# A change to a kernel

A Trainium2 kernel in raw Bass. Each change is traced through the code before it is run; then its result is given, and at the end why.

## The inputs

From the reference program:

~~~python
D_MODEL = 2048
BATCH = 1
SEQ = 256
DEPTH = 1
GRID_W = 64
CTX_LEN = 256
EPS = 1e-6
RWKV_HEADS = 16
RWKV_HEAD = 64
RWKV_DIM = RWKV_HEADS * RWKV_HEAD
DECAY_LORA = 96
AAA_LORA = 96
GATE_LORA = 256
N_DIR = 2
DECAY_SCALE = math.exp(-0.5)
LNX_EPS = 64e-5
MLA_HEADS = 16
Q_LORA = 512
KV_LORA = 512
QK_NOPE = 128
QK_ROPE = 64
V_HEAD = 128
ROPE_THETA = 10000.0
ATTN_SCALE = (QK_NOPE + QK_ROPE) ** -0.5
Q_BLOCK = 128
D_FF = 5632
CONV_W = 3
N_BRANCH = 2
RWKV_IN = 3 * RWKV_DIM + N_DIR * DECAY_LORA + N_DIR * AAA_LORA + GATE_LORA
MLA_IN = Q_LORA + KV_LORA + QK_ROPE
GATE_IN = N_BRANCH * D_MODEL
D_IN = RWKV_IN + MLA_IN + GATE_IN
RWKV_SPLITS = [RWKV_DIM, 2 * RWKV_DIM, 3 * RWKV_DIM,
               3 * RWKV_DIM + N_DIR * DECAY_LORA,
               3 * RWKV_DIM + N_DIR * (DECAY_LORA + AAA_LORA)]
DEPTH_2 = 2
D_POOL = D_MODEL // 2
D_ATTN = D_MODEL // 2
D_MIX = D_POOL + D_ATTN
POOL_WINDOWS = (2, 4, 8, 16)
N_POOL_GROUPS = len(POOL_WINDOWS)
O_POOL_V = 0
def setup_inputs(seed=0):
    out = dict(first_inputs(seed))
    for name, value in second_inputs(seed + 1).items():
        if name != "x":
            out[name + "_2"] = value
    return out
def setup_inputs(seed=0):
    import zlib
    import numpy as np
    out = dict(_drawn_inputs(seed))
    spreads = {}
    factors = {'norm_mix_pre': 4.66,
     'norm_mix_post': 8.0,
     'norm_ffn_pre': 6.715,
     'norm_ffn_post': 8.0,
     'rwkv_k_k': 46.211,
     'rwkv_k_a': 6.018,
     'rwkv_lnx_w': 38.494,
     'rwkv_lnx_b': 37.079,
     'mla_q_norm': 8.0,
     'mla_kv_norm': 8.0,
     'gate_b': 8.0,
     'ffn_conv_b': 8.0,
     'norm_w_2': 4.159,
     'pool_scale_2': 6.495,
     'q_norm_w_2': 8.0,
     'k_norm_w_2': 8.0,
     'lambda_q1_2': 3.711,
     'lambda_k1_2': 23.709,
     'lambda_k2_2': 7.969,
     'subln_w_2': 42.324}
    for name, (base, spread) in spreads.items():
        noise = np.random.default_rng([zlib.crc32(name.encode()), seed]).standard_normal(out[name].shape)
        drawn = base * np.exp(spread * noise) if base else spread * noise
        out[name] = __import__('jax').numpy.asarray(drawn.astype(out[name].dtype))
    for name, factor in factors.items():
        out[name] = (out[name] * factor).astype(out[name].dtype)
    return out
~~~

## The kernel

This version passes the check below. Parts that the changes do not touch are left out, as marked.

~~~python
from contextlib import ExitStack
import numpy as np
import concourse.bass as bass
from concourse import mybir
F32 = mybir.dt.float32
F32R = mybir.dt.float32r
ACT = mybir.ActivationFunctionType
ALU = mybir.AluOpType
AX = mybir.AxisListType
P = 128
D = 2048
DC = D // P
TOK = 256
T2 = 2 * TOK
N = 512
EPS = 1e-6
RW = 1024
LORA = 96
# ... lines 19 to 30 left out
LA = 3
ADA_RAW = 3
ADA_HEAD = 8
HALF = D // 2
PHASES = [("ckv", 1, 16, 4, 3), ("kpe", 1, 16, 1, 0), ("cq", 1, 16, 4, 3), ("mla", 8, 8, 7, 7),
          ("kv", 4, 16, 4, 3), ("r", 2, 16, 4, 3), ("lora", 1, 16, 4, 3), ("gl", 1, 16, 2, 1),
# ... lines 37 to 41 left out
def _bases():
    chunk, block, done = {}, {}, {}
    c = b = d = 0
    for name, n, nc_, nb, nd in PHASES:
        chunk[name], block[name], done[name] = c, b, d
        c, b, d = c + n * nc_, b + n * nb, d + n * nd
# ... lines 48 to 58 stand in the diff
       ("subln", 2), ("lambda", 8)]
VOFF, _o = {}, 0
for _n, _w in VEC:
# ... lines 62 to 129 left out
def head_constants():
    c = np.zeros((P, HCOLS), np.float32)
    half, row = np.arange(P) // 64, np.arange(P) % 32
    for i, n in enumerate("qk"):
# ... lines 134 to 138 left out
def at(labels, label, it=0, base=0):
    return base + it * len(labels) + labels.index(label) + 1
class Own:
    def __init__(self, eng, sem):
        self.eng, self.sem, self.n = eng, sem, 0
# ... lines 144 to 147 left out
def build(nc, A, out):
    ctx = ExitStack()
    with ctx:
        def sem(name):
            return ctx.enter_context(nc.semaphore(name))
        SBUF0 = 16512
        def sb(name, shape, kb, dt=F32):
            return nc.alloc_sbuf_tensor_at(name, shape, dt, offset=SBUF0 + int(kb * 1024))
        psum = ctx.enter_context(nc.psum_tensor("psum", [P, 8, 512], F32))
        PS = [psum[:, i, :] for i in range(8)]
        raw = sb("raw", [P, RAW, 2, N], 0)
        whi = sb("whi", [P, HL, N], 16, F32R)
        wlo = sb("wlo", [P, HL, N], 24, F32R)
        ada_raw = [sb(f"ada_raw{i}", [P, 2, N], kb) for i, kb in enumerate((32, 36, 60.5))]
        red_raw = [sb(f"red_raw{i}", [P, HALF], 32 + 4 * i) for i in range(2)]
        ada_head = sb("ada_head", [P, 8, 2, N], 70 + 64)
# ... lines 164 to 176 left out
        D0 = 70
# ... lines 178 to 200 left out
        qraw = sb("qraw", [P, TOK], D0 + 116)
        qpad = [sb("qpad0", [P, 2, TOK], D0 + 117), sb("qpad1", [P, 2, TOK], 62.5)]
        prob = sb("prob", [P, 4, T2], D0 + 119)
# ... lines 204 to 209 stand in the diff
        junk_e = sb("junk_e", [P, 2, HALF], D0 + 125)
        cond_l = sb("cond_l", [P, 2, D], D0 + 121.75)
        junk_l = sb("junk_l", [P, 2, HALF], D0 + 113.75)
        wl = sb("wl", [P, 2, T2], D0 + 64)
        al = sb("al", [P, 2, T2], D0 + 68)
        gl = sb("gl", [P, 2, TOK], D0 + 72)
# ... lines 216 to 293 left out
        v2 = sb("v2", [P, 4, N], D0 + 112)
# ... lines 295 to 308 left out
        def C(name, a=0, b=None):
            w = dict(CONST)[name]
            return con[:, COFF[name] + a:COFF[name] + (w if b is None else b)]
# ... lines 312 to 324 left out
        w_used = sem("w_used")
        blk_done = sem("blk_done")
        blk_free = sem("blk_free")
        ada_in = [sem(f"ada_in{i}") for i in range(ADA_RAW)]
# ... lines 329 to 335 left out
        red_done = sem("red_done")
# ... lines 337 to 357 left out
        MLA_DVE = ["q", "nmx0", "nmx1", "pn0", "pn1", "nmx2", "nmx3", "pn2", "pn3", "o0", "o1"]
        MLA_ACT = ["exp0", "exp1", "exp2", "exp3", "pT0", "pT1", "pT2", "pT3"]
# ... lines 360 to 365 stand in the diff
        v_in = sem("v_in")
        rw_in2 = sem("rw_in2")
# ... lines 368 to 372 left out
        def scan_steps(*more):
            return [f"Z{d}{i}" for i in range(1, 7) for d in range(2)] + list(more)
# ... lines 375 to 426 left out
        def units_at(l, k, step):
            return [u for u, first in enumerate(STARTS[l]) if first + LAG[l][step] == k]
# ... lines 429 to 458 left out
        def like(buf, dst):
            return buf.rearrange("p (s t) -> p s t", t=TOK) if len(dst.shape) == 3 else buf
        rkv = nc.dram_tensor("rkv", (24, P, T2), F32, kind="Internal").ap()
# ... lines 462 to 466 left out
        def _(sp):
            def seg(view, c0, lc0, nch):
                for r in range(nch // 2):
                    lc = lc0 + 2 * r
                    src = view(r)
# ... lines 472 to 475 left out
                    sp.dma_start(raw[:, slot, :, 0:src.shape[2]], src).then_inc(raw_in[slot], 16)
            def cols(w, col, n=N, r0=0):
# ... lines 478 to 481 left out
            def ada_group(g):
                col = (g + 4) % ADA_HEAD * N
                for kh in range(8):
# ... lines 485 to 487 left out
                    sp.dma_start(ada_head[:, kh, :, :], A["w_ada"][256 * kh:256 * kh + 256, col:col + N].rearrange("(a p) n -> p a n", p=P)).then_inc(ada_hin[kh], 16)
            for g in range(4):
                ada_group(g)
            for r0, r1, g in ((0, 2, 4), (2, 4, 5), (4, 6, 6), (6, 8, 7)):
                seg(cols(w_in, MLA0 + 512, N, r0), C0["ckv"], 2 * r0, 2 * (r1 - r0))
# ... lines 493 to 496 left out
            with sp.Fori(0, 8) as it:
                cu, cq_ = sp.snap(it * N), sp.snap(it * 384)
                seg(cols(A["w_ukv"], cu), C0["mla"] + it * 8, 0, 4)
                seg(cols(A["w_uq"], cq_, 384), C0["mla"] + it * 8, 4, 4)
            with sp.Fori(0, 4) as it:
                col = sp.snap(it * N + RW)
                seg(cols(w_in, col), C0["kv"] + it * 16, 0, 16)
            with sp.Fori(0, 2) as it:
                col = sp.snap(it * N)
                seg(cols(w_in, col), C0["r"] + it * 16, 0, 16)
            seg(cols(w_in, 3 * RW), C0["lora"], 0, 16)
            seg(cols(w_in, 3 * RW + 4 * LORA, 256), C0["gl"], 0, 16)
            with sp.Fori(0, 8) as it:
                col = sp.snap(it * N + GATE0)
                seg(cols(w_in, col), C0["gate"] + it * 16, 0, 16)
            for name, w in (("rproj", "w_rwkv_proj"), ("mproj", "w_mla_proj"), ("wout", "w_out")):
                n = 8 if name == "rproj" else 16
                with sp.Fori(0, 4) as it:
                    col = sp.snap(it * N)
                    seg(cols(A[w], col), C0[name] + it * n, 0, n)
            def down(row0, row1, c0, lc0):
                for n in range(4):
                    seg(lambda r: A["w_down"][bass.ds((row0, row1)[r], 256), n * N:n * N + N].rearrange("(a p) n -> p a n", p=P),
# ... lines 520 to 522 left out
            with sp.Fori(0, 10) as it:
                c = C0["ffn"] + it * 48
                col, r0, r1 = sp.snap(it * N + N), sp.snap(it * N), sp.snap(it * N + 256)
# ... lines 526 to 528 left out
            down(10 * N, 10 * N + 256, C0["ffn1"], 0)
            for l in range(2):
                w = A["w_in_2"][l]
                def pairs(name, col0):
                    with sp.Fori(0, 2) as it:
                        col = sp.snap(it * N + col0)
                        seg(cols(w, col), C0[f"{name}{l}"] + it * 16, 0, 16)
                def heads(it):
                    for i, col in enumerate((2048, 3072, 4096)):
                        seg(cols(w, it * N + col), C0[f"qkv{'ab'[it]}{l}"], 16 * i, 16)
# ... lines 539 to 543 left out
                with sp.Fori(0, 4) as it:
                    col = sp.snap(it * N)
# ... lines 546 to 551 left out
        def _(pool):
            for i in range(4):
                pool.dma_start(xT[:, 4 * i:4 * i + 4, :], A["xT"][:, 4 * i:4 * i + 4, :]).then_inc(xT_in[i], 16)
            def reduce_in(n0, n1):
                for m in range(n0 // 2, n1 // 2):
                    if m >= 2:
                        pool.wait_ge(red_done, 2 * m - 2)
                    pool.dma_start(red_raw[m % 2][:, :], A["w_adaT"][m // 2 * P:m // 2 * P + P, m % 2 * HALF:m % 2 * HALF + HALF]).then_inc(red_in[m % 2], 16)
            def ada_half(w, col, it, j, kh):
                c = 8 * j + kh
                if not isinstance(it, int) or it > 0 or c >= ADA_RAW:
                    pool.wait_ge(ada_used, 24 * it + c - ADA_RAW + 1 + 8 * ADA_HEAD)
                if not isinstance(it, int):
                    pool.sem_inc(pool_gate, 1)
                pool.dma_start(ada_raw[c % ADA_RAW][:, :, :], A[w][256 * kh:256 * kh + 256, bass.ds(col, N)].rearrange("(a p) n -> p a n", p=P)).then_inc(ada_in[c % ADA_RAW], 16)
            pool.wait_ge(mla_dve, 8 * len(MLA_DVE))
            pool.dma_start(o_keep, oT[:, :, :]).then_inc(o_saved, 16)
            pool.dma_start(cond_e[:, :, :], A["cond"]).then_inc(cond_in, 16)
# ... lines 570 to 604 stand in the diff
            def lora_in(f0):
                pool.dma_start(lw2[0:LORA, 0:2, :], A["w2"][:, :, bass.ds(f0, P)]).then_inc(rw_in, 16)
                pool.dma_start(lw2[0:LORA, 2:4, :], A["a2"][:, :, bass.ds(f0, P)]).then_inc(rw_in, 16)
            def receptance_in(r0):
                pool.dma_start(r_t[:, :], rkv[bass.ds(r0, 1), :, TOK:T2].rearrange("o p t -> p (o t)")).then_inc(rw_in, 16)
            def values_in(v0):
                pool.dma_start(v_t[:, :], rkv[bass.ds(v0, 1), :, :].rearrange("o p t -> p (o t)")).then_inc(v_in, 16)
            keys_in(8, 0)
# ... lines 613 to 618 stand in the diff
                cols_ = [snap(it * 2 * N + ADA_HEAD * N), snap(it * 2 * N + ADA_HEAD * N + N), snap(it * N)]
                next_ = snap(it * 2 * N + ADA_HEAD * N + 2 * N)
                pool.wait_ge(rw_dve, it * len(RW_DVE) + len(FIRST_DVE))
                pool.sem_inc(pool_gate, 1)
                def group(j, *khs):
                    for kh in khs:
                        ada_half(("w_ada", "w_ada", "w_ada_2")[j], cols_[j], it, j, kh)
# ... lines 626 to 637 left out
                pool.sem_inc(pool_gate, 1)
                if not last:
                    values_in(v1)
                group(2, *range(3, 8))
                if not last:
                    for kh in range(ADA_RAW):
                        ada_half("w_ada", next_, it + 1, 0, kh)
# ... lines 645 to 655 left out
            pool.wait_ge(ada_used, 8 * (ADA_HEAD + 24))
            pool.wait_ge(w_used, C0["gate"] + 8)
            reduce_in(RED_EARLY, RED_EARLY + 4 + 2 * RED_GATE)
            pool.wait_ge(cond_in2, 16)
            pool.dma_start(oT[:, :, :], o_keep).then_inc(o_in, 16)
            reduce_in(RED_EARLY + 4 + 2 * RED_GATE, RED_EARLY + 7 * RED_GATE + 4)
# ... lines 662 to 665 left out
            reduce_in(RED_EARLY + 7 * RED_GATE + 4, RED_ALL)
            pool.wait_ge(u_lo, 44)
            pool.wait_ge(red_done, RED_ALL)
# ... lines 669 to 672 left out
            for l in range(2):
# ... lines 674 to 686 left out
                else:
                    for i in range(2):
                        pool.wait_ge(w_used, C0["out1"] + 16 * i)
# ... lines 690 to 692 left out
        def _(pe):
            def ada_mm(kh, src):
                for kk in range(2):
                    for nh in range(2):
                        t = 32 * (2 * kk + nh)
                        mm = pe.matmul(PS[4][t:t + 32, 0:256], sc[:, 2 * kh + kk, :], src[:, kk, nh * 256:nh * 256 + 256],
                                       start=(kh == 0), stop=(kh == 7), tile_position=(0, t))
                mm.then_inc(ada_used, 1)
            def ada_half(it, j, kh):
                c = 8 * j + kh
                pe.wait_ge(ada_in[c % ADA_RAW], it * 128 + (c // ADA_RAW + 1) * 16)
                if kh == 0:
                    pe.wait_ge(mod_ready, it * 3 + ADA_HEAD + j)
                ada_mm(kh, ada_raw[c % ADA_RAW])
            def ada_final(g, cond):
                pe.wait_ge(ada_out, g + 1)
                for m in range(4):
                    mm = pe.matmul(PS[4][:, 256 + 2 * m:258 + 2 * m], ada_sb[:, (m % 2) * P:(m % 2) * P + P],
                                   C("sel", 4 * cond + 2 * (m // 2), 4 * cond + 2 * (m // 2) + 2), start=True, stop=True)
                mm.then_inc(ada_fin, 1)
            def seg(c0, lc0, nch, b0, nblk, product, each=True, ready=None, between=None, parts=None, back=0):
                for k in range(nch):
# ... lines 715 to 720 left out
                    for m in range(nblk):
# ... lines 722 to 725 left out
                        pairs, dst, first = product(m, k, slot)
# ... lines 727 to 731 left out
                    mm.then_inc(w_used, 1)
                    if between:
                        between(k)
            def rows(xhi, xlo, T, bank=0):
                def product(m, k, slot):
                    wh, wl = whi[:, slot, m * P:m * P + P], wlo[:, slot, m * P:m * P + P]
# ... lines 738 to 742 left out
            def total(n, j, of, src, bank=5, squares=None):
# ... lines 744 to 747 left out
                pe.matmul(PS[bank][:, 0:src.shape[-1]], ones, src, start=(j == 0), stop=(j == of - 1)).then_inc(n_mm, 1)
# ... lines 749 to 764 left out
            def shifts(k):
                if k % 4 == 0 and k < 12:
                    head_group(5 + k // 4)
                if k % 4 == 1 and k < 12:
                    head_final(5 + k // 4)
# ... lines 770 to 776 left out
            seg(C0["ckv"], 0, 16, 0, 4, h2, each=False, ready=0, between=shifts)
            pe.wait_ge(mod_ready, ADA_HEAD)
# ... lines 779 to 782 left out
            def ukv(m, k, slot):
                if m < 2:
                    wh, wl = whi[:, slot, m * P:m * P + P], wlo[:, slot, m * P:m * P + P]
                    return [(wh, ckvhi[:, k, :]), (wh, ckvlo[:, k, :]), (wl, ckvhi[:, k, :])], PS[m][:, :], True
                t = m - 2
                wh, wl = whi[:, slot, 256:512], wlo[:, slot, 256:512]
                xh, xl = ckvhi[:, k, t * P:t * P + P], ckvlo[:, k, t * P:t * P + P]
                return [(xh, wh), (xh, wl), (xl, wh)], PS[2 + t // 2][:, (t % 2) * 256:(t % 2) * 256 + 256], t % 2 == 0
# ... lines 791 to 855 left out
            def first_free(m):
                pe.wait_ge(blk_free, B0["kv"] + min(m - 2, 0))
            seg(C0["kv"], 0, 16, B0["kv"], 4, h2, each=first_free, between=lambda k: attention(7, k))
            for it in range(1, 4):
                seg(C0["kv"] + it * 16, 0, 16, B0["kv"] + it * 4, 4, h2)
            for it in range(2):
                seg(C0["r"] + it * 16, 0, 16, B0["r"] + it * 4, 4, h1)
            def lora(m, k, slot):
                wh, wl_ = whi[:, slot, m * LORA:m * LORA + P], wlo[:, slot, m * LORA:m * LORA + P]
                return [(wh, hhi[:, :, k, :]), (wh, hlo[:, :, k, :]), (wl_, hhi[:, :, k, :])], PS[m][:, :], True
# ... lines 866 to 873 stand in the diff
            ch = lambda c: slice(c * CH, c * CH + CH)
            def key_norms(done, ready):
                ready()
# ... lines 877 to 879 left out
            def lora_rows(done, step, ready):
                ready()
                j = ("w0", "w1", "a0", "a1").index(step)
                done(pe.matmul(PS[5 + j % 2][:, :], lw2[0:LORA, j, :], (wl if j < 2 else al)[0:LORA, j % 2, :], start=True, stop=True), step)
# ... lines 884 to 889 left out
            def chunk_pairs(done, d):
# ... lines 891 to 894 left out
                done(mm, f"al{d}")
# ... lines 896 to 909 left out
            for it in range(8):
# ... lines 911 to 917 left out
                def ada(j, *khs):
                    for kh in khs:
                        ada_half(it, j, kh)
                def from_keys(d):
# ... lines 922 to 924 left out
                    for b in range(2):
                        for i, l in enumerate((b_s[d], k_s[d])):
# ... lines 927 to 930 left out
                def turn(src, label):
                    for b in range(4):
                        mm = pe.transpose(PS[7][:, blk(b)], src[:, blk(b)], ident)
# ... lines 934 to 1054 left out
                ada_final(it * 3 + ADA_HEAD, 0)
# ... lines 1056 to 1080 left out
                ada_final(it * 3 + ADA_HEAD + 1, 0)
                act_at("a1")
                done(pe.matmul(PS[6][:, 0:TOK], bones, bonus[:, :], start=True, stop=True), "bon")
                level_xy(1, 5)
# ... lines 1085 to 1090 stand in the diff
                solve(0)
                ada(2, 1)
                solve(1)
# ... lines 1094 to 1106 left out
                for i in range(1, 7):
# ... lines 1108 to 1116 left out
                    if i == 6:
                        ada_final(it * 3 + ADA_HEAD + 2, 1)
# ... lines 1119 to 1160 left out
            def down(c0, lc0, g, gate_b=None):
                pe.wait_ge(u_lo, g * 4 + 4)
                free = [False, gate_b is not None and (lambda m: pe.wait_ge(blk_free, gate_b + m + 1)),
# ... lines 1164 to 1311 left out
        def _(act):
            own = Own(act, act_own)
            def hi(c0, lcs, width=N):
                for lc in lcs:
                    c = c0 + lc
                    if lc % 2 == 0:
                        act.wait_ge(raw_in[(lc // 2) % RAW], 2 * c0 + 16 * (lc // 8 + 1))
                    if not isinstance(c, int) or c >= HL:
                        act.wait_ge(w_used, c - HL + 1)
                    act.activation(whi[:, lc % HL, 0:width], raw[:, (lc // 2) % RAW, lc % 2, 0:width], ACT.Copy).then_inc(w_hi, 1)
            def ada_take(g):
                act.wait_ge(ada_used, g * 8 + 8)
                act.activation(ada_sb[:, :], PS[4][:, 0:256], ACT.Copy).then_inc(ada_out, 1)
            def block_done(c_end, d0, m, nblk):
                if m < nblk - 1:
                    act.wait_ge(blk_done, d0 + m + 1)
                else:
                    act.wait_ge(w_used, c_end)
            na, nf, nt = [0], [0], [0]
            def square(n, j, src, dst):
                if j >= 2:
                    act.wait_ge(n_mm, M0[n] + j - 1)
                act.activation(dst, src, ACT.Square).then_inc(n_sq, 1)
            def root(n, dst, bank, width, steps=None):
                act.wait_ge(n_mm, M0[n + 1] if steps is None else M0[n] + steps)
                act.activation(dst, PS[bank][:, 0:dst.shape[-1]], ACT.Sqrt, bias=C("eps", 0, 1), scale=1.0 / width).then_inc(n_std, 1)
            def split(n, T, buf, dst):
                for k in range(n):
                    act.wait_ge(n_f32, nf[0] + 1)
                    act.activation(dst(k), like(buf[:, 1 + na[0] % 2, 0:T], dst(k)), ACT.Copy).then_inc(n_hi, 1)
                    na[0] += 1
                    nf[0] += 1
            def shifted_split(T, buf, shift, dst, after, width=N, then=None):
                for k in range(DC):
# ... lines 1346 to 1358 left out
                    act.activation(dst(k), like(f, dst(k)), ACT.Copy).then_inc(n_hi, 1)
# ... lines 1360 to 1384 left out
            for m in range(4):
                block_done(c + 16, D1["ckv"], m, 4)
                act.activation(ckv[:, m, :], PS[m][:, :], ACT.Copy).then_inc(blk_free, 1)
# ... lines 1388 to 1390 left out
            act.wait_ge(w_used, c + 16)
            act.activation(kpe[:, :], PS[4][:, :], ACT.Copy).then_inc(blk_free, 1)
# ... lines 1393 to 1402 left out
            for m in range(4):
                block_done(c + 16, D1["cq"], m, 4)
                act.activation(cq[:, m, :], PS[m][:, 0:TOK], ACT.Copy).then_inc(blk_free, 1)
# ... lines 1406 to 1414 left out
            def turned(a, u):
                act.wait_ge(mla_pe, at(MLA_PE, f"T{u}", a))
                act.activation((probT, probT2)[u // 2][:, :, (u % 2) * P:(u % 2) * P + P],
                               PS[6][:, :].rearrange("p (k q) -> p k q", q=P), ACT.Copy).then_inc(mla_act, 1)
            for it in range(8):
                c = C0["mla"] + it * 8
                d0 = D1["mla"] + it * 7
# ... lines 1422 to 1434 left out
                for m, dst in enumerate((k_sb[it % 2][:, 0, :], k_sb[it % 2][:, 1, :], v_sb[it % 2][:, 0:2, :], v_sb[it % 2][:, 2:4, :])):
                    if m == 3:
                        act.wait_ge(w_used, c + 4)
                    else:
                        act.wait_ge(blk_done, d0 + (1, 2, 4)[m])
                    act.activation(dst, PS[m][:, :], ACT.Copy).then_inc(blk_free, 1)
# ... lines 1441 to 1450 left out
                for m, dst in enumerate((qn[it % 2][:, 0, :], qn[it % 2][:, 1, :], qraw[:, :])):
                    if m == 2:
                        act.wait_ge(w_used, c + 8)
                    else:
                        act.wait_ge(blk_done, d0 + 5 + m + 1)
                    act.activation(dst, PS[m][:, 0:TOK], ACT.Copy).then_inc(blk_free, 1)
            def shifted(c, d0, m, nblk, latents=False, end=16, n=None):
                block_done(c + end, d0, m, nblk)
                act.wait_ge(sh_done, n + 1 - (m if nblk == 4 else 2 + m))
                if latents:
                    act.activation(pad[:, m, 1, 1:TOK + 1], PS[m][:, 0:TOK], ACT.Copy).then_inc(blk_free, 1)
                else:
                    act.activation(pad[:, m, :, 1:TOK + 1], PS[m][:, :].rearrange("p (s t) -> p s t", t=TOK), ACT.Copy).then_inc(blk_free, 1)
            for it in range(4):
                c = C0["kv"] + it * 16
# ... lines 1466 to 1477 left out
                elif it == 1:
                    hi(c, range(LA, LA + 3))
                    act.wait_ge(cond_in, 16)
                    for j in range(2):
                        act.activation(cond_e[:, j, :], cond_e[:, j, :], ACT.Silu).then_inc(cond_ready, 1)
# ... lines 1483 to 1486 left out
                for m in range(4):
                    shifted(c, D1["kv"] + it * 3, m, 4, n=it * 4 + m)
            for it in range(2):
                c = C0["r"] + it * 16
                hi(c, range(LA, 16 + LA))
                for m in range(4):
                    shifted(c, D1["r"] + it * 3, m, 4, True, n=it * 4 + 16 + m)
            c = C0["lora"]
            hi(c, range(LA, 16))
            hi(c, range(16, 16 + LA), 256)
# ... lines 1497 to 1511 stand in the diff
            def key_root(done, pe_at):
                pe_at("kn")
                done(act.activation(knrm[:, :], PS[6][:, 0:8], ACT.Sqrt), "kn")
            def key_spread(done, dve_at):
                dve_at("rc")
                done(act.activation(kn_tok[:, :, :].rearrange("p b (h c) -> p (b h) c", c=CH), knrm[:, :].unsqueeze(2).to_broadcast([P, 8, CH]), ACT.Copy), "nx")
            def lora_out(done, step, pe_at):
                j = ("w0", "w1", "a0", "a1").index(step)
                pe_at(step)
                done(act.activation(sig[:, j, :] if j < 2 else icl[j - 2][:, :], PS[5 + j % 2][:, :], ACT.Sigmoid, bias=pv[:, j:j + 1]), step)
# ... lines 1522 to 1535 left out
            fd = lambda n: act.wait_ge(rw_dve, at(FIRST_DVE, n))
            key_squares(first_done, 0)
            key_root(first_done, fp)
# ... lines 1539 to 1544 stand in the diff
            for it in range(8):
                pe_at = lambda n: act.wait_ge(rw_pe, at(RW_PE, n, it, len(FIRST_PE)))
                dve_at = lambda n: act.wait_ge(rw_dve, at(RW_DVE, n, it, len(FIRST_DVE)))
# ... lines 1548 to 1554 left out
                def a_turned(d):
                    pe_at(f"ta{d}")
                    done(act.activation(atok_r[d][:, :, :, 0:64].rearrange("p h b c -> p b h c"), PS[7][:, :].rearrange("p (b h c) -> p b h c", h=2, c=64), ACT.Copy), f"ta{d}")
                def turned(label, dst):
                    pe_at("trv" if label == "v" else label)
                    done(act.activation(dst[:, :, :], b4(7), ACT.Copy), label)
                def x_out(d, l):
                    pe_at(f"X{d}{l}")
                    done(act.activation(xinv[d][:, :, :], g8(2 * d), ACT.Copy), f"X{d}{l}")
                def y_out(d, l):
                    pe_at(f"Y{d}{l}")
                    done(act.activation(yinv[d][:, :, :], g8(2 * d + 1), ACT.Copy), f"Y{d}{l}")
                def values_out(d):
                    pe_at(f"P1{d}")
                    done(act.activation(atok_r[d][:, :, :, 64:P], PS[7][:, :].rearrange("p (h b c) -> p h b c", h=2, c=64), ACT.Copy), f"P1{d}")
                def solved(d):
                    pe_at(f"WU{d}")
                    done(act.activation(wu[d][:, 0, :, :], b4(2 * d), ACT.Copy), f"WU{d}")
# ... lines 1573 to 1588 left out
                ada_take(it * 3 + ADA_HEAD)
# ... lines 1590 to 1609 left out
                ada_take(it * 3 + ADA_HEAD + 1)
                y_out(1, 5)
                pe_at("g")
                done(act.activation(gsb[:, :], PS[5][:, 0:TOK], ACT.Copy), "gs")
# ... lines 1614 to 1616 left out
                ada_take(it * 3 + ADA_HEAD + 2)
                pe_at("YZ")
                done(act.activation(yacc[:, :].rearrange("p (b e c) -> p b e c", e=2, c=CH), psum[:, 2:4, 0:P].rearrange("p e (b c) -> p b e c", c=CH), ACT.Copy), "yc")
                dve_at("Z16")
                chunk_decays(done)
            def split_hi(src, dst, g, n=4):
                act.activation(dst[:, n * g:n * g + n, :], src[:, n * g:n * g + n, :], ACT.Copy).then_inc(s_hi, 1)
            for half, dst in enumerate((g_rwkv, g_mla)):
                for it in range(4):
                    c, d0 = C0["gate"] + half * 64 + it * 16, D1["gate"] + half * 12 + it * 3
# ... lines 1627 to 1638 left out
                    for m in range(4):
                        block_done(c + 16, d0, m, 4)
                        act.activation(dst[:, bass.ds(it * 4 + m, 1), :], PS[it % 2 * 4 + m][:, 0:TOK].unsqueeze(1), ACT.Sigmoid,
                                       bias=Vd("gate_b", it * 4 + 16 * half + m)).then_inc(blk_free, 1)
            act.wait_ge(w_used, C0["rproj"])
# ... lines 1644 to 1659 left out
            for it in range(4):
# ... lines 1661 to 1671 left out
                for m in range(4):
                    block_done(c + 16, D1["wout"] + it * 3, m, 4)
                    act.activation(wo[:, 4 * it + m, :], PS[m][:, 0:TOK], ACT.Copy).then_inc(blk_free, 1)
# ... lines 1675 to 1682 left out
            def gate_out(c_end, d0):
                for m in range(4):
                    block_done(c_end, d0, m, 4)
                    act.activation(gpad[:, m, 1:TOK + 1], PS[m][:, 0:TOK], ACT.Copy).then_inc(blk_free, 1)
# ... lines 1687 to 1692 left out
            def u_split(b):
                for m in range(4):
                    act.wait_ge(blk_free, b + m + 1)
                    act.activation(uhi[:, m, :], ge[:, m, :], ACT.Copy).then_inc(u_hi, 1)
# ... lines 1697 to 1740 left out
            for l in range(2):
# ... lines 1742 to 1751 left out
                for it in range(2):
                    c = C0[f"poolv{l}"] + it * 16
                    hi(c, range(LA if it else LA + 14, 16 + LA))
                    for m in range(4):
# ... lines 1756 to 1758 left out
                        if l == 0:
                            act.activation(xp[:, m, :, 16:16 + TOK], PS[m][:, :].rearrange("p (s t) -> p s t", t=TOK), ACT.Copy).then_inc(blk_free, 1)
                        else:
                            act.activation(xp[:, m, 1, 16:16 + TOK], PS[m][:, 0:TOK], ACT.Copy).then_inc(blk_free, 1)
                def done(ins):
                    ins.then_inc(at_act[l], 1)
                def heads(it):
# ... lines 1766 to 1773 left out
                    for i in range(3):
# ... lines 1775 to 1790 left out
                        for m in range(4):
                            block_done(c + 16 * i + 16, d0 + 3 * i, m, 4)
                            ts = slice(t0 if i == 0 else 0, T2)
                            dst = qk[:, 4 * i + m, ts] if i < 2 else v2[:, m, :]
                            act.activation(dst, PS[m][:, 0:dst.shape[1]], ACT.Copy).then_inc(blk_free, 1)
# ... lines 1796 to 1823 left out
                def gates(name, it):
                    for k in range(32):
# ... lines 1826 to 1830 left out
                        if it == 1 and k == 31:
                            act.wait_ge(at_dve[l], 2 * len(AT_DVE[l]))
                            act.activation(mixhi0[:, :, t0:T2], mix[:, 0:2, t0:T2], ACT.Copy).then_inc(s_hi, 1)
# ... lines 1834 to 1846 left out
                act.wait_ge(w_used, C0[f"out{l}"])
# ... lines 1848 to 1868 left out
        def _(dve):
            own = Own(dve, dve_own)
            def lo(c0, lcs, width=N):
                for lc in lcs:
                    dve.wait_ge(w_hi, c0 + lc + 1)
                    dve.tensor_tensor(wlo[:, lc % HL, 0:width], raw[:, (lc // 2) % RAW, lc % 2, 0:width],
                                      whi[:, lc % HL, 0:width].bitcast(F32), ALU.subtract).then_inc(w_lo, 1)
            def reduced(n, cond, junk, acc=None):
                m, j = n // 2, n % 2
                dve.wait_ge(red_in[m % 2], 16 * (m // 2) + 16)
                if n >= 2:
                    dve.wait_ge(red_done, n - 1)
                b = m // 2 + 32
                acc = mod2[:, b, j:j + 1] if acc is None else acc[:, j:j + 1]
                dve.tensor_tensor_reduce(junk[:, n % 2, :], red_raw[m % 2][:, :], cond[:, j, m % 2 * HALF:m % 2 * HALF + HALF], 1.0,
                                         acc if m % 2 else V("b_ada_2", b), ALU.mult, ALU.add, acc).then_inc(red_done, 1)
            def ada_bias(g, mod, bias, n):
                dve.wait_ge(ada_fin, g + 1)
                dve.tensor_tensor(mod[:, bass.ds(n, 4), :], PS[4][:, 256:264].rearrange("p (m j) -> p m j", j=2),
                                  Vd(bias, n, 4).unsqueeze(2).to_broadcast([P, 4, 2]), ALU.add).then_inc(mod_ready, 1)
# ... lines 1889 to 1905 left out
            def modulated(T, src, buf, rs, hi_of, lo_of, after, width=N, first=None):
                for k in range(DC):
# ... lines 1908 to 1914 left out
                    dve.tensor_tensor(buf[:, i % 2, 0:T], src(k), rs[:, 0:T], ALU.mult).then_inc(n_tt, 1)
# ... lines 1916 to 1921 left out
            def gained(n, T, src, buf, rs, g, hi_of, lo_of):
                for k in range(n):
# ... lines 1924 to 1928 left out
                    dve.scalar_tensor_tensor(buf[:, 1 + i % 2, 0:T], src(k), g(k), rs[:, 0:T], ALU.mult, ALU.mult).then_inc(n_f32, 1)
                    rest.dst[i] = (lo_of(k), hi_of(k), 1 + i % 2)
# ... lines 1931 to 1934 left out
            dve.tensor_scalar(mu_keep[:, :], V("mu", 0, 30), -1.0, 1.0, ALU.mult, ALU.add)
            dve.tensor_scalar(mu_half[:, :], V("mu", 0, 30), 0.5, None, ALU.mult)
# ... lines 1937 to 1944 left out
            own.then(dve.scalar_tensor_tensor(gain[:, :, :], mod1[:, 16:32, :], 1.0, V("mix_pre", 0, 16).unsqueeze(2).to_broadcast([P, 16, 2]),
# ... lines 1946 to 2002 left out
            for it in range(8):
# ... lines 2004 to 2016 left out
                if it:
                    head(it - 1, 0)
# ... lines 2019 to 2036 stand in the diff
            lo_reduced.n = 0
            for it in range(4):
                c = C0["kv"] + it * 16
                if it == 0:
# ... lines 2041 to 2047 left out
                    lo(c, (9, 10))
                    head(7, 1)
                    own.then(dve.memset(sh_a[:, 0, 0:1], 0.0))
# ... lines 2051 to 2080 stand in the diff
            eye8 = C("eye64").unsqueeze(1).to_broadcast([P, 8, CH])
            TT, TS, STT = dve.tensor_tensor, dve.tensor_scalar, dve.scalar_tensor_tensor
            hb = lambda buf: buf[:, :, :].rearrange("p (h b) c -> p h b c", b=4)
            be = lambda buf: buf[:, :, :].rearrange("p (b e) c -> p b e c", e=2)
            bec = lambda buf: buf[:, :].rearrange("p (b e c) -> p b e c", e=2, c=CH)
            def sums(done, d, act_at):
# ... lines 2087 to 2092 left out
                else:
                    own.then(TT(ex3, tot[d][:, :].unsqueeze(2).to_broadcast([P, 8, CH]), in3, ALU.subtract))
# ... lines 2095 to 2127 left out
            def normed(done, act_at, slot):
# ... lines 2129 to 2133 left out
                done(TT(y_all[:, bass.ds(slot, 1), :], fin[:, 0, :].unsqueeze(1), gsb[:, :].unsqueeze(1), ALU.mult), "out")
# ... lines 2135 to 2152 left out
            fa = lambda n: dve.wait_ge(rw_act, at(FIRST_ACT, n))
            fp = lambda n: dve.wait_ge(rw_pe, at(FIRST_PE, n))
            dve.wait_ge(rw_in, 80)
# ... lines 2156 to 2161 stand in the diff
            key_unit(first_done, fp)
            bonus_keys(first_done)
            for d in range(2):
# ... lines 2165 to 2169 left out
            for it in range(8):
# ... lines 2171 to 2179 left out
                def start_inverse(d):
                    pe_at(f"al{d}")
# ... lines 2182 to 2193 left out
                def chunk_steps(d):
                    pe_at(f"GH{d}")
                    own.then(TT(be(g1t[d]), eb(5, 0), C("eye64").unsqueeze(1).unsqueeze(1).to_broadcast([P, 4, 2, CH]), ALU.add))
                    done(TT(be(hd[d]), eb(5, 256), dec[d][:, :].rearrange("p (b e) -> p b e", e=2).unsqueeze(3).to_broadcast([P, 4, 2, CH]), ALU.mult), f"GH{d}")
# ... lines 2198 to 2208 left out
                def ada(j):
                    if j < 2:
                        ada_bias(it * 3 + ADA_HEAD + j, mod1, "b_ada", it * 8 + 4 * ADA_HEAD + 4 * j)
                    else:
                        ada_bias(it * 3 + ADA_HEAD + j, mod2, "b_ada_2", it * 4)
# ... lines 2214 to 2262 left out
            def split_lo(src, hi_, lo_, g, n=4):
# ... lines 2264 to 2266 left out
                TT(lo_[:, s, :], src[:, s, :], hi_[:, s, :].bitcast(F32), ALU.subtract).then_inc(s_lo, 1)
            def block_done(c_end, d0, m, nblk):
                if m < nblk - 1:
                    dve.wait_ge(blk_done, d0 + m + 1)
                else:
                    dve.wait_ge(w_used, c_end)
# ... lines 2273 to 2283 left out
            for it in range(4):
# ... lines 2285 to 2290 left out
                for m in range(4):
                    block_done(c + 8, D1["rproj"] + it * 3, m, 4)
                    n = bass.ds(it * 4 + m, 1)
                    TT(mrg[:, n, :], PS[it % 2 * 4 + m][:, 0:TOK].unsqueeze(1), g_rwkv[:, n, :], ALU.mult).then_inc(blk_free, 1)
            dve.wait_ge(blk_free, B0["mproj"])
            for it in range(4):
# ... lines 2297 to 2301 left out
                for m in range(4):
                    block_done(c + 16, D1["mproj"] + it * 3, m, 4)
                    n = bass.ds(it * 4 + m, 1)
                    TT(g_mla[:, n, :], PS[it % 2 * 4 + m][:, 0:TOK].unsqueeze(1), g_mla[:, n, :], ALU.mult).then_inc(blk_free, 1)
# ... lines 2306 to 2316 left out
            def residual(n, dst, src, g0, post, ready):
# ... lines 2318 to 2322 left out
                for k in range(DC):
                    if k % 4 == 0:
                        own.then(TT(src[:, k:k + 4, :], src[:, k:k + 4, :], rs[:, 0:TOK].unsqueeze(1).to_broadcast([P, 4, TOK]), ALU.mult))
                    STT(dst(k), src[:, k, :], cf[:, k:k + 1], x1[:, k, :], ALU.mult, ALU.add).then_inc(x1_done, 1)
            def gains(mod, s, g, n=DC):
                own.then(STT(gain[:, :, :], mod[:, s:s + DC, :], 1.0, g.unsqueeze(2).to_broadcast([P, DC, 2]), ALU.add, ALU.mult))
            dve.wait_ge(mod_ready, ADA_HEAD + 24)
# ... lines 2330 to 2385 left out
            dve.wait_ge(red_done, RED_ALL)
            for l in range(2):
# ... lines 2388 to 2538 left out
                def out_add(it, ahead):
# ... lines 2540 to 2550 left out
                    for m in range(4):
# ... lines 2552 to 2556 left out
                        STT(xall[:, n, TOK:T2], PS[m][:, T - TOK:T].unsqueeze(1), gate(0), xall[:, n, TOK:T2], ALU.mult, ALU.add).then_inc(blk_free, 1)
# ... lines 2558 to 2565 left out
def layout(x):
# ... lines 2567 to 2569 left out
    mu = x["rwkv_mu"][0]
# ... lines 2571 to 2591 left out
    cond = np.tile(np.stack([x["c_2"].reshape(D), x["c_ctx_2"].reshape(D)])[None], (P, 1, 1))
# ... lines 2593 to 2598 left out
    lora = lambda w: np.concatenate([w[0].transpose(1, 0, 2), np.zeros((LORA, 2, P), np.float32)], 2)
# ... lines 2600 to 2615 left out
~~~

## The check

Each version is built for the chip and then run in the instruction-level simulator with its race detector on. The run must end, and the outputs must be finite and agree with the reference within bounds. A version can fail by a data race, a semaphore race, a deadlock, NaN or inf, wrong values, a read of memory that it has not written, or a refusal by the build. The simulator fills memory that was never written with NaN and refuses most reads of bytes that still belong to an earlier tile.

## Change 1, to the kernel above

~~~diff
--- before.py
+++ after.py
@@ -48,11 +48,11 @@
     return chunk, block, done
 C0, B0, D1 = _bases()
 RED_FIRST = 8
-RED_KV0, RED_KV, RED_R, RED_GL, RED_GATE, RED_WOUT = 0, 16, 6, 8, 6, 8
+RED_KV0, RED_KV, RED_R, RED_GL, RED_GATE, RED_WOUT = 0, 16, 3, 0, 7, 8
 RED_EARLY = RED_KV0 + 3 * RED_KV + 2 * RED_R + RED_KV + RED_GL
 RED_MID = RED_EARLY + 7 * RED_GATE + 4 * RED_WOUT
 RED_ALL = 256
-RED_FFN = [10 if i < RED_ALL - RED_MID - 90 else 9 for i in range(10)]
+RED_FFN = [11 if i < RED_ALL - RED_MID - 100 else 10 for i in range(10)]
 VEC = [("b_ada", 96), ("mix_pre", 16), ("mix_post", 16), ("ffn_pre", 16), ("ffn_post", 16), ("gate_b", 32),
        ("conv_w0", 44), ("conv_w1", 44), ("conv_w2", 44), ("conv_b", 44), ("q_norm", 4), ("kv_norm", 4),
        ("mu", 30), ("b_ada_2", 96), ("norm_2", 32), ("pool_scale", 16), ("qn_2", 2), ("kn_2", 2),
@@ -204,6 +204,7 @@
         probT = sb("probT", [P, 4, TOK], D0 + 127)
         probT2 = sb("probT2", [P, 4, TOK], D0 + 131)
         pad = sb("pad", [P, 4, 2, TOK + 2], D0 + 106)
+        pad_g = sb("pad_g", [P, 2, TOK + 2], D0 + 0)
         sh_a = sb("sh_a", [P, 2, TOK], D0 + 115)
         sh_out = sb("sh_out", [P, 4, T2], D0 + 117)
         cond_e = sb("cond_e", [P, 2, D], D0 + 74)
@@ -360,6 +361,7 @@
         sh_done = sem("sh_done")
         sh_st = [sem(f"sh_st{i}") for i in range(4)]
         sh_free = sem("sh_free")
+        pad_g_ok = sem("pad_g_ok")
         lora_act = sem("lora_act")
         pool_gate = sem("pool_gate")
         rw_in = sem("rw_in")
@@ -570,35 +572,30 @@
             pool.sem_inc(sh_free, 1)
             reduce_in(0, 4)
             n_red = 4
-            for it in range(4):
-                if it == 1:
+            base = 0
+            for p_, n in enumerate((RED_KV, RED_KV, RED_KV, RED_R, RED_R, RED_KV)):
+                for m in range(4):
+                    if p_:
+                        reduce_in(n_red, base + (2 * m + 1) * n // 16 + 4)
+                        n_red = base + (2 * m + 1) * n // 16 + 4
+                    pool.wait_ge(sh_done, p_ * 4 + m + 2)
+                    if p_ < 4:
+                        pool.dma_start(rkv[p_ * 4 + 8 + m, :, :], sh_out[:, m, :]).then_inc(sh_st[m], 16)
+                    else:
+                        pool.dma_start(rkv[p_ * 4 - 16 + m, :, TOK:T2], sh_out[:, m, 0:TOK]).then_inc(sh_st[m], 16)
+                for m in range(4):
+                    pool.wait_ge(sh_st[m], p_ * 16 + 16)
+                pool.sem_inc(sh_free, 1)
+                if p_ == 0:
                     pool.wait_ge(cond_ready, 2)
                     pool.dma_start(cond_keep, cond_e[:, :, :]).then_inc(cond_st, 16)
-                more = (RED_KV0 if it == 0 else RED_KV)
-                reduce_in(n_red, n_red + more)
-                n_red += more
-                for m in range(4):
-                    pool.wait_ge(sh_done, it * 4 + m + 2)
-                    pool.dma_start(rkv[it * 4 + 8 + m, :, :], sh_out[:, m, :]).then_inc(sh_st[m], 16)
-                for m in range(4):
-                    pool.wait_ge(sh_st[m], it * 16 + 16)
-                pool.sem_inc(sh_free, 1)
-            for it in range(2):
-                reduce_in(n_red, n_red + RED_R)
-                n_red += RED_R
-                for m in range(4):
-                    pool.wait_ge(sh_done, it * 4 + 16 + m + 2)
-                    pool.dma_start(rkv[it * 4 + m, :, TOK:T2], sh_out[:, m, 0:TOK]).then_inc(sh_st[m], 16)
-                for m in range(4):
-                    pool.wait_ge(sh_st[m], it * 16 + 80)
-                pool.sem_inc(sh_free, 1)
-            reduce_in(n_red, RED_EARLY)
+                base += n
+                last = min(base + 4, RED_EARLY)
+                reduce_in(n_red, last)
+                n_red = last
             pool.wait_ge(cond_st, 16)
-            pool.wait_ge(red_done, RED_EARLY)
-            for c in range(ADA_RAW):
-                ada_half("w_ada", ADA_HEAD * N, 0, 0, c)
             pool.wait_ge(o_saved, 16)
-            pool.wait_ge(sh_done, 31)
+            pool.wait_ge(sh_done, 29)
             def keys_in(k0, r0):
                 pool.dma_start(k_t[:, :], rkv[bass.ds(k0, 1), :, :].rearrange("o p t -> p (o t)")).then_inc(rw_in, 16)
                 pool.dma_start(pv[:, 0:7], A["pvec"][bass.ds(r0, 1), :, :].rearrange("o p t -> p (o t)")).then_inc(rw_in, 16)
@@ -613,6 +610,9 @@
             lora_in(0)
             receptance_in(0)
             values_in(16)
+            pool.wait_ge(red_done, RED_EARLY)
+            for c in range(ADA_RAW):
+                ada_half("w_ada", ADA_HEAD * N, 0, 0, c)
             def pair(it, snap, last):
                 f0, r0, v1 = snap(it * P), snap(it), snap(it + 17)
                 f1, r1, k1 = snap(it * P + P), snap(it + 1), snap(it + 9)
@@ -866,8 +866,8 @@
             seg(C0["lora"], 0, 16, B0["lora"], 4, lora)
             seg(C0["gl"], 0, 16, B0["gl"], 2, h1)
             pe.wait_ge(blk_free, B0["gate"])
-            pe.wait_ge(lora_act, 4)
-            pe.wait_ge(sh_done, 31)
+            pe.wait_ge(lora_act, 2)
+            pe.wait_ge(sh_done, 29)
             HS = [slice(0, 64), slice(64, P)]
             TILES4 = [(h, e) for h in range(2) for e in range(2)]
             blk = lambda b: slice(b * P, b * P + P)
@@ -1085,6 +1085,8 @@
                 ada(2, 0)
                 dve_at("kk")
                 pe.wait_ge(rw_in2, it * 32 + 32)
+                if it == 0:
+                    pe.wait_ge(lora_act, 4)
                 for k in range(2):
                     mm = pe.matmul(PS[5][:, 0:TOK], g2s[:, k, :], gl[:, k, :], start=(k == 0), stop=(k == 1))
                 done(mm, "g")
@@ -1497,15 +1499,16 @@
             for m in range(4):
                 shifted(c, D1["lora"], m, 4, n=24 + m)
             c = C0["gl"]
-            hi(c, range(LA, 16), 256)
-            hi(c, range(16, 16 + LA))
-            for m in range(2):
-                shifted(c, D1["gl"], m, 2, True, n=28 + m)
-            act.wait_ge(sh_done, 31)
+            hi(c, range(LA, 13), 256)
+            act.wait_ge(sh_done, 27)
             for d in range(2):
                 act.activation(wl[0:LORA, d, :], wl[0:LORA, d, :], ACT.Tanh).then_inc(lora_act, 1)
+            hi(c, range(13, 16), 256)
+            hi(c, range(16, 16 + LA))
+            act.wait_ge(pad_g_ok, 1)
             for m in range(2):
-                act.activation(gl[:, m, :], gl[:, m, :], ACT.Sigmoid).then_inc(lora_act, 1)
+                block_done(c + 16, D1["gl"], m, 2)
+                act.activation(pad_g[:, m, 1:TOK + 1], PS[m][:, 0:TOK], ACT.Copy).then_inc(blk_free, 1)
             def key_squares(done, p):
                 act.wait_ge(rw_in, p * 80 + 80)
                 done(act.activation(kk[:, :], k_t[:, :], ACT.Square, scale=pv[:, 4:5]), "sq")
@@ -1539,6 +1542,9 @@
             key_spread(first_done, fd)
             for s in ("w0", "w1", "a0", "a1"):
                 lora_out(first_done, s, fp)
+            act.wait_ge(sh_done, 31)
+            for m in range(2):
+                act.activation(gl[:, m, :], gl[:, m, :], ACT.Sigmoid).then_inc(lora_act, 1)
             for d in range(2):
                 decays(first_done, d, fd)
             chunk_decays(first_done)
@@ -2019,18 +2025,30 @@
                 lo(c, (9, 10))
                 if it:
                     head(it - 1, 1)
-            def shift(m, mu, n, dst, latents=False):
+            def shift(m, mu, n, dst, latents=False, src=None):
                 s = slice(1, 2) if latents else slice(0, 2)
                 dve.wait_ge(blk_free, n[0])
-                src = pad[:, m, s, :]
+                src = pad[:, m, s, :] if src is None else src
                 own.then(dve.tensor_tensor(sh_a[:, s, :], src[:, :, 0:TOK], src[:, :, 2:TOK + 2], ALU.add))
                 own.then(dve.tensor_scalar(sh_a[:, s, :], sh_a[:, s, :], mu_half[:, bass.ds(mu, 1)], None, ALU.mult))
                 dve.scalar_tensor_tensor(dst, src[:, :, 1:TOK + 1], mu_keep[:, bass.ds(mu, 1)], sh_a[:, s, :], ALU.mult, ALU.add).then_inc(sh_done, 1)
                 dve.wait_ge(sh_done, n[1] + 1)
             both = lambda b: b.rearrange("p (s t) -> p s t", t=TOK)
-            def lo_reduced(c, cond, junk, n, skip=0, width=N, after=N):
+            def kv_shift(it, m):
+                if m == 0:
+                    dve.wait_ge(sh_free, it + 1)
+                shift(m, it * 4 + 8 + m, (B0["kv"] + it * 4 + m + 1, it * 4 + m + 1), both(sh_out[:, m, :]))
+            def r_shift(it, m):
+                if m == 0:
+                    dve.wait_ge(sh_free, it + 5)
+                shift(m, it * 4 + m, (B0["r"] + it * 4 + m + 1, it * 4 + 16 + m + 1), sh_out[:, m, 0:TOK].unsqueeze(1), True)
+            def lora_shift(m):
+                shift(m, 24 + m, (B0["lora"] + m + 1, 24 + m + 1), both((wl if m < 2 else al)[:, m % 2, :]))
+            def lo_reduced(c, cond, junk, n, skip=0, width=N, after=N, shifts=None):
                 for i in range(skip, 16):
                     lo(c, (LA + i,), after if LA + i >= 16 else width)
+                    if shifts and i % 2 == 1 and i < 8:
+                        shifts(i // 2)
                     for _ in range((i - skip + 1) * n // (16 - skip) - (i - skip) * n // (16 - skip)):
                         reduced(lo_reduced.n, cond, junk)
                         lo_reduced.n += 1
@@ -2051,30 +2069,26 @@
                     dve.memset(pad[:, :, :, :], 0.0).then_inc(sh_done, 1)
                     lo(c, range(11, 16 + LA))
                 if it == 1:
-                    lo(c, range(LA, LA + 4))
+                    for i in range(4):
+                        lo(c, (LA + i,))
+                        kv_shift(0, i)
                     dve.wait_ge(cond_ready, 2)
                 if it:
-                    lo_reduced(c, cond_e, junk_e, RED_KV, 4 if it == 1 else 0)
-                for m in range(4):
-                    if m == 0:
-                        dve.wait_ge(sh_free, it + 1)
-                    shift(m, it * 4 + 8 + m, (B0["kv"] + it * 4 + m + 1, it * 4 + m + 1), both(sh_out[:, m, :]))
+                    lo_reduced(c, cond_e, junk_e, RED_KV, 4 if it == 1 else 0, shifts=(lambda m: kv_shift(it - 1, m)) if it > 1 else None)
             for it in range(2):
-                c = C0["r"] + it * 16
-                lo_reduced(c, cond_e, junk_e, RED_R)
-                for m in range(4):
-                    if m == 0:
-                        dve.wait_ge(sh_free, it + 5)
-                    shift(m, it * 4 + m, (B0["r"] + it * 4 + m + 1, it * 4 + 16 + m + 1), sh_out[:, m, 0:TOK].unsqueeze(1), True)
-            c = C0["lora"]
-            lo_reduced(c, cond_e, junk_e, RED_KV, after=256)
-            for m in range(4):
-                shift(m, 24 + m, (B0["lora"] + m + 1, 24 + m + 1), both((wl if m < 2 else al)[:, m % 2, :]))
+                lo_reduced(C0["r"] + it * 16, cond_e, junk_e, RED_R, shifts=lambda m: r_shift(0, m) if it else kv_shift(3, m))
+            lo_reduced(C0["lora"], cond_e, junk_e, RED_KV, after=256, shifts=lambda m: r_shift(1, m))
             c = C0["gl"]
-            lo_reduced(c, cond_e, junk_e, RED_GL, width=256)
+            for i in range(16):
+                lo(c, (LA + i,), N if LA + i >= 16 else 256)
+                if i % 2 == 0 and i < 8:
+                    lora_shift(i // 2)
+                if i == 8:
+                    dve.wait_ge(w_used, C0["gl"])
+                    dve.memset(pad_g[:, :, :], 0.0).then_inc(pad_g_ok, 1)
             assert lo_reduced.n == RED_EARLY
-            for m in range(2):
-                shift(m, 28 + m, (B0["gl"] + m + 1, 28 + m + 1), gl[:, m, :].unsqueeze(1), True)
+            def gl_shift(m):
+                shift(m, 28 + m, (B0["gl"] + m + 1, 28 + m + 1), gl[:, m, :].unsqueeze(1), True, pad_g[:, m:m + 1, :])
             m64 = lambda i: C("masks", i * CH, i * CH + CH)
             mask8 = lambda i: m64(i).unsqueeze(1).to_broadcast([P, 8, CH])
             mask4 = lambda i: m64(i).unsqueeze(1).unsqueeze(1).to_broadcast([P, 2, 4, CH])
@@ -2156,6 +2170,8 @@
             for buf in (yacc, bv, gsb):
                 own.then(dve.memset(buf[:, :], 0.0))
             key_inverse(first_done, fa)
+            for m in range(2):
+                gl_shift(m)
             for d in range(2):
                 sums(first_done, d, fa)
             key_directions(first_done, fa)
~~~

### Trace

**Step 1. Inventory, in diff order.**
- Constants: RED_R 3, RED_GL 0, RED_GATE 7, RED_FFN 11/10. They set reduction counts on `red_raw`, `red_in`, `red_done`.
- `pad_g` is new, [P,2,258] F32 at D0+0, with a new semaphore `pad_g_ok`.
- Pool: one six-phase loop stores `sh_out` to `rkv` and interleaves `reduce_in`. The `sh_done` wait drops from 31 to 29. The first three `ada_half` loads and the `red_done` wait move after `values_in(16)`.
- PE: `lora_act` 2 and `sh_done` 29 up front, `lora_act` 4 before the first "g" product (bank 5).
- ACT: Tanh after chunk 12 of gl, gl blocks from banks 0-1 into `pad_g`, and Sigmoid on `gl` after `lora_out`.
- DVE: shifts move into the next phase's `lo` loop, `pad_g` is memset at i == 8, and `gl_shift` follows `key_inverse`.

**Step 2. Do the counts close?** RED_EARLY = 0+48+6+16+0 = 70. RED_MID = 70+49+32 = 151. RED_FFN: 256-151-100 = 5, so 5*11+5*10 = 105 = 256-151. DVE runs 3*16+3+3+16 = 70 reductions before `assert lo_reduced.n == RED_EARLY`. The assertion holds.

**Step 3. Pool phases 0 and 1.** `reduce_in(0, 4)` loads m=0,1. Phase 0 waits `sh_done` 2..5. The pad memset gives 1 and `kv_shift(0, 0..3)` gives 2..5, all before any reduction. Then `sh_free` becomes 2, `cond_ready` 2 comes from the Silus, and `reduce_in(4, 20)` loads m=2..9. m=9 waits `red_done` 16, which is exactly the end of it=1 (n=0..15 need only m≤7).
Phase 1, base 16: m=0 goes to 21 (no load), then waits `sh_done` 6. m=1 goes to 23: load 10 waits `red_done` 18, and n=17 is done at i=1 after the shift. `sh_done` 7 comes at i=3, before n=19. m=2 loads 11 (wait 20, n=19 at i=3). m=3 loads 12 (wait 22, n=21 at i=5). The shift at i=7 needs n=22 done, from load 11, already issued. No cycle here.

**Step 4. Do the thin R phases or the last phase starve?** Phase 2 repeats phase 1 and ends at 52 (m≤25, waiting 48). Phase 3, n=3, base 48: the targets are 52,52,52,53, none loads. Then `reduce_in(53, 55)` loads m=26, waiting 50; r it=0 reductions fall at i=5,10,15, so i=10 gives 50. Phase 4, base 51: m=3 gives 56, load 27, waiting 52; i=5 gives 52 and the shift it precedes is at i=7. `reduce_in(56, 58)` loads 28, waiting 54. Phase 5, base 54: loads 29,30,31 wait 56,58,60, met after i=1,3,5. `reduce_in(65, 70)` loads 32..34, covering n≤69. Every load is issued once, in order.
`sh_free` is 1 plus the phases done: `r_shift(0,0)` wants 5 and `r_shift(1,0)` wants 6, both incremented before the trailing `reduce_in`. `sh_st[m]` reaches `p_*16+16` with one DMA in flight per semaphore, so no wait can be met by another DMA's share.

**Step 5. `rkv` rows and `sh_out` reuse.** Phases 0..3 write rows 8..23 and phases 4,5 write 0..7, as before. Rewriting `sh_out` waits for all four stores through `sh_free`. `keys_in(8, 0)` follows full-count `sh_st` waits, so the DRAM read is ordered.

**Step 6. Can ACT overwrite `pad` before the delayed shift reads it?** `shifted` waits `sh_done` n+1-m. For kv it=1 that is 5, meaning all four kv it=0 shifts. For r it=0 it is 17, for lora 25. Each set is finished by i=7 of the current phase. In the other direction, DVE's first shift waits `blk_free`, which ACT gives before it starts the next phase's `hi`. The needed `lo` chunks through 16+LA-1 were already made. The chain has no cycle.

**Step 7. gl phase.** DVE makes chunks 3..18 at i=0..15, with widths changing to N at 16, as `hi` does. `hi(c, range(13, 16), 256)` starts on an odd chunk with no `raw_in` wait; chunk 12 of the same pair waited already. Tanh waits `sh_done` 27: lora shifts 24 and 25 are the two `wl` halves, giving 26 and 27 at i=0 and 2. DVE reaches i=2 with chunk 5, well inside ACT's 3..12.

**Step 8. `pad_g`: written before read?** The memset covers all 2*258 columns, borders included. ACT waits `pad_g_ok`, then `block_done`, writes 1:257 and increments `blk_free`; `gl_shift` waits B0["gl"]+m+1. The slice `pad_g[:, m:m+1, :]` is [P,1,258], matching `sh_a[:, 1:2, :]` and `gl[:, m, :].unsqueeze(1)`. The operands are SBUF F32.

**Step 9. What else owns D0+0..D0+2.016 KiB?** The allocations in lines 178 to 200 are left out. The memset waits `w_used` C0["gl"], so all lora products have ended; they read `hhi[:, :, k, :]`, both streams. gl uses `h1`, whose definition is not printed. The wait fits an overlay on the context half, but neither that placement nor the absence of an early rwkv buffer there can be shown.

**Step 10. What went with `sh_done` 31?** On Pool and DVE the old value implied that gl's products had ended. Now Pool may load `k_t`, `lw2`, `r_t`, `v_t`, and DVE may memset `yacc`, `bv`, `gsb`, while PE is on the last gl chunks. Would they hit the latent halves of `hhi`/`hlo`? The gate columns of `w_in` are multiplied after the rwkv loop; if they use the same latents, those halves must stay intact and cannot hold rwkv buffers. The gate product lines are left out, as are the buffer offsets, so this is inference. `sh_a` at D0+115 is likewise live longer, against unprinted neighbours.
`red_done` 70 no longer precedes `keys_in`, but 29 is signalled by DVE after every reduction in its strict FIFO queue. The Trainium skill's PSUM page states that FIFO for VectorE.

**Step 11. `ada_raw` over `red_raw`.** `ada_raw[0..1]` at 32 and 36 share bytes with `red_raw`. The moved loads still follow `pool.wait_ge(red_done, RED_EARLY)`, which closes it. `rw_in` still gets five DMAs, 80.

**Step 12. Late `gl` chain.** ACT: `key_root`, `key_spread`, `lora_out`, wait 31. DVE: `key_inverse` needs ACT "kn", then `gl_shift` needs only `blk_free`, then `sums`. PE supplies "w0".."a1" on `lora_act` 2 and `sh_done` 29, the latter signalled by the last `al` shift. It needs `lora_act` 4 only at "g". No cycle.

**Step 13. Odd late boundary.** `reduce_in(88, 123)` covers m=44..60, and the next starts at 123//2 = 61. None is skipped. m=60 waits 118, below 119. The unseen lines between are not judged.

**Step 14. Weighing.** No printed line yields a fault. The riskiest new access is `pad_g` at D0+0: `dve.wait_ge(w_used, C0["gl"])` closes it against lora reads, while overlap with early rwkv buffers stays unseen. The forecast is a pass, with a data race through an overlay as the main alternative.

Verdict before the run: it passes the check (chance of passing: 70 in 100).

### Result

The version passed the check. It also gave the right result on a Trainium2 chip.

## Why change 1 passed

A near version deadlocked:

~~~text
DeadlockException: Deadlock detected!
simulate(): machine quiescent with 42 timeline(s) still parked — deadlock:
  core 0 I-1957: parked on SemWait { wait: SyncWait { sync_type: semaphore, id: 152, ant_name: Some("sh_done"), wait_mode: sem_ge_imm, wait_value: Some(8), wait_reg: None }, receive_overhead_ns: 8 }
  core 0 I-34954: parked on SemWait { wait: SyncWait { sync_type: semaphore, id: 111, ant_name: Some("w_used"), wait_mode: sem_ge_imm, wait_value: Some(153), wait_reg: None }, receive_overhead_ns: 8 }
[cut]
~~~

From that version to this one:

~~~diff
--- before.py
+++ after.py
@@ -573,27 +573,25 @@
             reduce_in(0, 4)
             n_red = 4
-            for it in range(4):
-                if it == 1:
+            base = 0
+            for p_, n in enumerate((RED_KV, RED_KV, RED_KV, RED_R, RED_R, RED_KV)):
+                for m in range(4):
+                    if p_:
+                        reduce_in(n_red, base + (2 * m + 1) * n // 16 + 4)
+                        n_red = base + (2 * m + 1) * n // 16 + 4
+                    pool.wait_ge(sh_done, p_ * 4 + m + 2)
+                    if p_ < 4:
+                        pool.dma_start(rkv[p_ * 4 + 8 + m, :, :], sh_out[:, m, :]).then_inc(sh_st[m], 16)
+                    else:
+                        pool.dma_start(rkv[p_ * 4 - 16 + m, :, TOK:T2], sh_out[:, m, 0:TOK]).then_inc(sh_st[m], 16)
+                for m in range(4):
+                    pool.wait_ge(sh_st[m], p_ * 16 + 16)
+                pool.sem_inc(sh_free, 1)
+                if p_ == 0:
                     pool.wait_ge(cond_ready, 2)
                     pool.dma_start(cond_keep, cond_e[:, :, :]).then_inc(cond_st, 16)
-                more = (RED_KV0 if it == 0 else RED_KV)
-                reduce_in(n_red, n_red + more)
-                n_red += more
-                for m in range(4):
-                    pool.wait_ge(sh_done, it * 4 + m + 2)
-                    pool.dma_start(rkv[it * 4 + 8 + m, :, :], sh_out[:, m, :]).then_inc(sh_st[m], 16)
-                for m in range(4):
-                    pool.wait_ge(sh_st[m], it * 16 + 16)
-                pool.sem_inc(sh_free, 1)
-            for it in range(2):
-                reduce_in(n_red, n_red + RED_R)
-                n_red += RED_R
-                for m in range(4):
-                    pool.wait_ge(sh_done, it * 4 + 16 + m + 2)
-                    pool.dma_start(rkv[it * 4 + m, :, TOK:T2], sh_out[:, m, 0:TOK]).then_inc(sh_st[m], 16)
-                for m in range(4):
-                    pool.wait_ge(sh_st[m], it * 16 + 80)
-                pool.sem_inc(sh_free, 1)
-            reduce_in(n_red, RED_EARLY)
+                base += n
+                last = min(base + 4, RED_EARLY)
+                reduce_in(n_red, last)
+                n_red = last
             pool.wait_ge(cond_st, 16)
             pool.wait_ge(o_saved, 16)
~~~

It holds because Pool's `red_raw` loads are spread between its waits for the delayed shifts. With the passing lines, `reduce_in(n_red, base + (2 * m + 1) * n // 16 + 4)` runs, from `p_` 1 on, before each `pool.wait_ge(sh_done, p_ * 4 + m + 2)`. At `p_` 1, load 10 precedes the wait for 7, load 11 precedes the wait for 8, and their own `red_done` waits (18 and 20) are met by n=17 and n=19.

The near version loaded once per phase: `reduce_in(4, 20)`, loads 2 to 9, then waits for 6, 7, 8, 9. DVE in kv pass 2 reduces n=16 to 19 at i=0 to 3 and signals 6 and 7 at i=1 and 3. At i=4 it needs n=20, from load 10, while the shift that gives 8 comes at i=5. Pool is parked on `sh_done` 8, as printed.

The second line agrees. C0["kv"] is 112, so pass 2 starts at 144. DVE's last `lo` made chunk 7, PE reached `w_used` 152, and with HL = 4 (2 KiB slots from 16 to 24 KiB) ACT's `hi` of chunk 12 waits for 153. The engines behind both ids are inferred from these values; DVE's own parked line is cut. The deciding rule is in the code: a load must not queue behind a signal that DVE gives only after consuming that load.

The trace in hindsight. The forecast was right. Step 3 decided it, running phase 1 trip by trip (loads 10, 11, 12 against `sh_done` 7, 8, 9); step 4 did so for the thin R phases and the last. Step 14 ranked `pad_g` as the riskiest access and left the load order unnamed there, though the near version broke on that order.

Steps 9, 10 and 13 rested on left-out lines: the owners of D0+0, the neighbours of `sh_a`, what the early loads and memsets overlay, and the code between the late reductions. The simulator's pass settles those doubts for its race and memory checks. The chip run shows right results there, without by itself proving every overlay ordered.

To carry over. When in-order work on one engine mixes consuming loads with giving signals, and the loading queue also waits on those signals, walk both queues trip by trip and check that each load is issued before the wait whose signal lies behind that load's consumption.
